# A change to a kernel

A Trainium2 kernel in Tile. Each change is traced through the code before it is run; then its result is given, and at the end why.

## The inputs

From the reference program:

~~~python
D_MODEL = 1024
BATCH = 1
SEQ = 1024
DEPTH = 1
CHUNK = 64
LEFT_CHUNKS = 8
BAND = (LEFT_CHUNKS + 1) * CHUNK
Q_BLOCK = 128
EPS = 1e-6
NEG = -1e30
A_HEADS = 8
A_HEAD_DIM = 64
A_WIDTH = A_HEADS * A_HEAD_DIM
REL_CLIP = 128
B_HEADS = 4
B_HEAD_DIM = 64
B_V_DIM = 2 * B_HEAD_DIM
B_QK_WIDTH = B_HEADS * 2 * B_HEAD_DIM
B_WIDTH = B_HEADS * B_V_DIM
T5_BUCKETS = 32
T5_MAX_DIST = 128
N_BRANCH = 2
D_FF = 2816
MIX_IN = 3 * A_WIDTH + 2 * B_QK_WIDTH + B_WIDTH + N_BRANCH * D_MODEL
SPLITS = list(np.cumsum([A_WIDTH, A_WIDTH, A_WIDTH, B_QK_WIDTH, B_QK_WIDTH, B_WIDTH]).tolist())
kernel_name = "hybrid_chunk_band_diff_attn_gated_macaron"
_drawn_inputs = setup_inputs
def setup_inputs(seed: int = 0) -> dict:
    key = jax.random.key(seed)
    ks = jax.random.split(key, 24)
    def dense(k, shape, fan_in):
        return jax.random.normal(k, shape, jnp.float32) * (fan_in ** -0.5)
    def gain(k, shape):
        return 1.0 + 0.05 * jax.random.normal(k, shape, jnp.float32)
    L = DEPTH
    return {
        "x": jax.random.normal(ks[0], (BATCH, SEQ, D_MODEL), jnp.float32),
        "ffn1_norm": gain(ks[1], (L, D_MODEL)),
        "ffn1_w_in": dense(ks[2], (L, D_MODEL, 2 * D_FF), D_MODEL),
        "ffn1_w_out": dense(ks[3], (L, D_FF, D_MODEL), D_FF),
        "mix_norm": gain(ks[4], (L, D_MODEL)),
        "w_mix_in": dense(ks[5], (L, D_MODEL, MIX_IN), D_MODEL),
        "b_gate": 0.02 * jax.random.normal(ks[6], (L, N_BRANCH * D_MODEL), jnp.float32),
        "rel_bias_a": 0.1 * jax.random.normal(ks[7], (L, A_HEADS, 2 * REL_CLIP + 1), jnp.float32),
        "lambda_q1": 0.1 * jax.random.normal(ks[8], (L, B_HEAD_DIM), jnp.float32),
        "lambda_k1": 0.1 * jax.random.normal(ks[9], (L, B_HEAD_DIM), jnp.float32),
        "lambda_q2": 0.1 * jax.random.normal(ks[10], (L, B_HEAD_DIM), jnp.float32),
        "lambda_k2": 0.1 * jax.random.normal(ks[11], (L, B_HEAD_DIM), jnp.float32),
        "subln_g": gain(ks[12], (L, B_V_DIM)),
        "t5_bias": 0.1 * jax.random.normal(ks[13], (B_HEADS, T5_BUCKETS), jnp.float32),
        "w_branch_a": dense(ks[14], (L, A_WIDTH, D_MODEL), A_WIDTH),
        "w_branch_b": dense(ks[15], (L, B_WIDTH, D_MODEL), B_WIDTH),
        "w_o": dense(ks[16], (L, D_MODEL, D_MODEL), D_MODEL),
        "ffn2_norm": gain(ks[17], (L, D_MODEL)),
        "ffn2_w_in": dense(ks[18], (L, D_MODEL, 2 * D_FF), D_MODEL),
        "ffn2_w_out": dense(ks[19], (L, D_FF, D_MODEL), D_FF),
        "final_norm": gain(ks[20], (D_MODEL,)),
    }
def setup_inputs(seed=0):
    import zlib
    import numpy as np
    out = dict(_drawn_inputs(seed))
    spreads = {}
    factors = {'b_gate': 8.0,
     'rel_bias_a': 8.0,
     'lambda_k1': 8.0,
     'lambda_q2': 8.0,
     'subln_g': 3.158,
     't5_bias': 2.675,
     'ffn2_norm': 3.146}
    for name, (base, spread) in spreads.items():
        noise = np.random.default_rng([zlib.crc32(name.encode()), seed]).standard_normal(out[name].shape)
        drawn = base * np.exp(spread * noise) if base else spread * noise
        out[name] = __import__('jax').numpy.asarray(drawn.astype(out[name].dtype))
    for name, factor in factors.items():
        out[name] = (out[name] * factor).astype(out[name].dtype)
    return out
~~~

## The kernel

This version passes the check below. Parts that the changes do not touch are left out, as marked.

~~~python
import math
from contextlib import ExitStack
import concourse.bass as bass
import concourse.tile as tile
from concourse import mybir
from concourse.masks import make_identity
from concourse._compat import with_exitstack
F32 = mybir.dt.float32
F32R = mybir.dt.float32r
AF = mybir.ActivationFunctionType
ALU = mybir.AluOpType
PSUM = bass.MemoryType.PSUM
DRAM = bass.MemoryType.DRAM
P = 128
S = 1024
D = 1024
NT = S // P
KT = D // P
HALF = 512
FF = 2816
NF = FF // P
NK = NF // 2
# ... lines 23 to 25 left out
EPS = 1e-6
BIG = 1e30
LAMBDA_INIT = 0.8 - 0.6 * math.exp(0.0)
QA, KA, VA, QB, KB, VB, GATE = 0, 512, 1024, 1536, 2048, 2560, 3072
T5_RUNS = [
    (-1023, -91, 15), (-90, -64, 14), (-63, -46, 13), (-45, -32, 12),
    (-31, -23, 11), (-22, -16, 10), (-15, -12, 9), (-11, -8, 8),
    (-7, -7, 7), (-6, -6, 6), (-5, -5, 5), (-4, -4, 4), (-3, -3, 3),
    (-2, -2, 2), (-1, -1, 1), (0, 0, 0), (1, 1, 17), (2, 2, 18), (3, 3, 19),
    (4, 4, 20), (5, 5, 21), (6, 6, 22), (7, 7, 23), (8, 11, 24),
# ... lines 36 to 42 stand in the diff
EB = 1152
@with_exitstack
def hybrid_layer_kernel(ctx, tc, x, ffn1_norm, ffn1_w_in, ffn1_w_out, mix_norm, w_mix_in,
                        b_gate, rel_bias_a, lambda_q1, lambda_k1, lambda_q2, lambda_k2,
                        subln_g, t5_bias, w_branch_a, w_branch_b, w_o, ffn2_norm,
                        ffn2_w_in, ffn2_w_out, final_norm, out):
    nc = tc.nc
    x, out = x[0], out[0]
    w_mix = w_mix_in[0]
    const = ctx.enter_context(tc.tile_pool(name="const", bufs=1))
    small = ctx.enter_context(tc.tile_pool(name="small", bufs=4))
    sb = ctx.enter_context(tc.tile_pool(name="sb", bufs=1))
    dram = ctx.enter_context(tc.tile_pool(name="dram", bufs=1, space=DRAM))
    def big(shape, name, dtype=F32R):
        return sb.tile(shape, dtype, tag="big", bufs=14, name=name)
    def raw_tile(shape, name="raw", dtype=F32):
        return sb.tile(shape, dtype, tag="raw", bufs=RAW, name=name)
    def unit(shape, name="unit"):
        return sb.tile(shape, F32R, tag="w", bufs=WU, name=name)
    def temp(shape, name="temp"):
        return sb.tile(shape, F32, tag="f", bufs=TF, name=name)
    def wtemp(shape, name, dtype=F32):
        return sb.tile(shape, dtype, tag="t", bufs=TT, name=name)
    def branch_unit(shape, name):
        return wtemp(shape, name, F32R)
    ident = const.tile([P, P], F32, name="ident")
    make_identity(nc, ident)
    junk = const.tile([P, HALF], mybir.dt.bfloat16, name="junk")
    neg_half = const.tile([P, 1], F32, name="neg_half")
    nc.vector.memset(neg_half, -0.5)
    def split(src, hi, lo, scale=None, on_pool=False):
        if scale is None:
            nc.scalar.copy(out=hi, in_=src)
        else:
            nc.scalar.activation(out=hi, in_=src, func=AF.Copy, scale=scale)
        h = hi.bitcast(F32)
        if scale is None:
            (nc.gpsimd if on_pool else nc.vector).tensor_tensor(out=lo, in0=src, in1=h, op=ALU.subtract)
        else:
            nc.vector.scalar_tensor_tensor(out=lo, in0=src, scalar=scale, in1=h,
                                           op0=ALU.mult, op1=ALU.subtract)
    def split_units(src, make=unit, on_pool=False):
        hi, lo = (make(list(src.shape), n) for n in ("whi", "wlo"))
        split(src, hi, lo, on_pool=on_pool)
        return hi, lo
    def add(out_, a, b, op=ALU.add):
        nc.vector.tensor_tensor(out=out_, in0=a, in1=b, op=op)
    def w_cols(w, c0, n, k0=0, nk=KT):
        return w.rearrange("(k p) f -> p k f", p=P)[:, k0:k0 + nk, c0:c0 + n]
    def load(src, tile_):
        nc.sync.dma_start(out=tile_, in_=src)
        return tile_
    def move(eng, dst, src):
        eng.dma_start(out=dst.bitcast(F32), in_=src.bitcast(F32))
    def mm3(ps, a, b, first, last, shared=False):
        nc.tensor.matmul(ps, a[0], b[0], start=first, stop=False, skip_group_check=shared)
        nc.tensor.matmul(ps, a[0], b[1], start=False, stop=False, skip_group_check=shared)
        nc.tensor.matmul(ps, a[1], b[0], start=False, stop=last, skip_group_check=shared)
    def load_gain(g, eng=nc.gpsimd):
# ... lines 102 to 109 stand in the diff
        return [xt[:, :HALF], xt[:, HALF:]]
    def store_rows(dst, xt):
        for d in range(2):
            nc.sync.dma_start(out=dst[:, d * HALF:(d + 1) * HALF], in_=xt[d])
    def rstd_row(xt):
        ssq = small.tile([P, 2], F32, tag="ssq", name="ssq")
        for d in range(2):
            nc.scalar.activation(out=junk, in_=xt[d], func=AF.Square,
                                 scale=D ** -0.5, accum_out=ssq[:, d:d + 1])
        v = small.tile([P, 1], F32, tag="v", name="v")
        nc.vector.scalar_tensor_tensor(out=v, in0=ssq[:, 0:1], scalar=EPS, in1=ssq[:, 1:2],
                                       op0=ALU.add, op1=ALU.add)
        return rsqrt(v)
# ... lines 123 to 168 stand in the diff
            add(t[name], a, b, ALU.subtract)
            return t[name]
        def get(name):
            if name == "T1":
                diff("T1", blocks["B12"], blocks["B11"])
            elif name == "T2":
                diff("T2", blocks["B22"], t["T1"])
            elif name == "T3":
# ... lines 177 to 183 stand in the diff
            self.ps, self.shape, self.sink, self.held, self.chains = ps, shape, sink, {}, {}
        def acc(self, m):
            name = PRODUCTS[m][2]
            first = name not in self.chains
            if first:
                n = math.prod(self.shape[1:])
                full = self.ps.tile([P, HALF], F32, tag="mm", bufs=6, name="prod")[:, :n]
                self.chains[name] = (full if len(self.shape) == 2 else
                                     full.rearrange("p (a b) -> p a b", a=self.shape[1]))
            return self.chains[name], first
        def after(self, m, p):
            def hold(name):
                self.held[name] = temp(self.shape, name)
                nc.scalar.copy(out=self.held[name], in_=p)
            def give(name, th, blk):
                h = self.held[name]
                add(h, p, h)
                self.sink(th, blk, h)
            if m in (0, 1, 3):
                hold(("c11", "c22", None, "c12")[m])
            elif m == 2:
                give("c11", 0, 0)
            elif m < 6:
# ... lines 207 to 242 stand in the diff
    def ffn_in(w_in, u, ps, extra=None):
        silu, hid = [], {}
        def put(name, i, src):
            nc.sync.dma_start(out=h_ops[name][i], in_=src)
        def hidden(j, th):
            i, odd = j // 2, j % 2
            if (th, odd) != (1, 0):
                put(("A11", "A22" if th else "A12")[odd], i, hid[j, th])
            if not (odd and th):
                return
            a11, a21, a12, a22 = (hid.pop(k) for k in ((j - 1, 0), (j - 1, 1), (j, 0), (j, 1)))
            s1, s2 = temp([P, HALF], "hs1"), temp([P, HALF], "hs2")
            add(s1, a21, a22)
            put("S1", i, s1)
            add(a21, a11, a21, ALU.subtract)
            put("S3", i, a21)
            add(s2, s1, a11, ALU.subtract)
# ... lines 260 to 301 stand in the diff
            for j0 in range(i0, i1, n):
                r = min(n, i1 - j0)
                b = raw_tile([P, 2, HALF], name) if n == 2 else big([P, 4, HALF], name, F32)
                nc.sync.dma_start(out=b[:, :r], in_=wv[int(name[1]) - 1][
                    :, j0:j0 + r, (int(name[2]) - 1) * HALF:int(name[2]) * HALF])
# ... lines 307 to 375 stand in the diff
    x_mix = drams(NT, [P, D], "xx")
    q_d = drams(8, [2, P, S], "q", F32R)
    k_d = drams(8, [2, P, S], "k", F32R)
    v_d = drams(2, [S, 2 * HALF], "v", F32R)
    g_d = drams(2 * KT, [P, S], "g")
    ta_d = drams(KT, [P, S], "ta")
    diag_a = dram.tile([A_HEADS, P, EA], F32, name="diag_a")
    diag_b = dram.tile([B_HEADS, P, EB], F32, name="diag_b")
    rows = lambda a: [a[t * P:(t + 1) * P, :] for t in range(NT)]
    gsub = const.tile([P, 1], F32, name="gsub")
    bg = const.tile([P, 16], F32, name="bg")
    neg_lam = const.tile([P, 1], F32, name="neg_lam")
    lams = []
    def setup(ps):
        def stage(shape, name):
            return sb.tile(shape, F32, tag="gain", bufs=1, name=name)
# ... lines 392 to 407 left out
        trb = ps.tile([P, 4, P], F32, tag="tr", bufs=2, name="trb")
# ... lines 409 to 412 left out
        def write_rows(diag, heads, length, src, e0, e1):
            r = P // heads
            for c in range(heads):
                nc.gpsimd.dma_start(out=diag[:, c * r:(c + 1) * r, e0:e1], in_=src)
# ... lines 417 to 422 left out
        tb = small.tile([P, 32], F32, tag="tb", bufs=1, name="tb")
        nc.gpsimd.dma_start(out=tb, in_=spread(t5_bias, B_HEADS, 32))
        for e0, e1 in ((0, EB - HALF), (EB - HALF, EB)):
            eb = stage([P, EB - HALF], "eb")
            for lo, hi, b in T5_RUNS:
                i0, i1 = max(lo + 1023, e0), min(hi + 1024, e1)
                if i0 < i1:
# ... lines 430 to 446 stand in the diff
            rw = [load(w_cols(w_mix, c0, HALF, 2 * r, 2), raw_tile([P, 2, HALF])) for r in range(4)]
            gets = [weight_ops({"B11": rw[q][:, :, :256], "B12": rw[q][:, :, 256:],
                                "B21": rw[2 + q][:, :, :256], "B22": rw[2 + q][:, :, 256:]},
                               [P, 2, 256]) for q in range(2)]
            def make_sink(a):
                def sink(th, blk, ap):
                    for s in range(2):
                        o = sb.tile([P, HALF], F32R, tag="f", bufs=TF, name="vo")
                        if br == 0:
                            hi = bass.AP(o.tensor, o.offset, [o.ap[0], [256, 2], [192, 2], [1, 64]])
                            lo = bass.AP(o.tensor, o[:, 64:65].offset, [o.ap[0], [256, 2], [64, 2], [1, 64]])
                            src = ap[:, s, :].rearrange("p (a b d) -> p a b d", a=2, b=2)
                        else:
                            hi, lo = (o.rearrange("p (h c d) -> p h c d", h=2, c=2)[:, :, c, :] for c in range(2))
                            src = ap[:, s, :].rearrange("p (h d) -> p h d", h=2)
                        split(src, hi, lo)
                        t = 4 * th + 2 * a + s
                        move(nc.sync, v_d[br][t * P:(t + 1) * P, blk * HALF:(blk + 1) * HALF], o)
                return sink
            ch = [Combine(ps, [P, 2, 256], make_sink(a)) for a in range(2)]
            for ms in ((0, 1), (2, 3), (4, 5), (6,)):
                ops = {}
                for a in range(2):
                    for m in ms:
                        an, bn, _ = PRODUCTS[m]
                        if a == 0:
                            ops[m] = [g(bn) for g in gets]
                        acc, first = ch[a].acc(m)
                        for s in range(2):
                            c = slice((2 * a + s) * P, (2 * a + s + 1) * P)
                            for k in range(4):
                                mm3(acc[:, s, :], [v[:, k, c] for v in u2[an]],
                                    [v[:, k % 2, :] for v in ops[m][k // 2]],
# ... lines 480 to 525 stand in the diff
    with tc.tile_pool(name="ps2", bufs=1, space=PSUM) as ps:
        e1, e2 = (small.tile([P, 1], F32, tag="le", bufs=2, name="le") for _ in range(2))
        nc.scalar.activation(out=e1, in_=lams[0], func=AF.Exp)
        nc.scalar.activation(out=e2, in_=lams[1], func=AF.Exp)
        nc.vector.tensor_tensor(out=e2, in0=e2, in1=e1, op=ALU.subtract)
        nc.vector.tensor_scalar(out=neg_lam, in0=e2, scalar1=-LAMBDA_INIT, scalar2=None, op0=ALU.add)
        def load_qkv(n):
            qs, ks, kl = (big([P, 2, S], name) for name in ("qs", "ks", "kl"))
            for c in range(2):
                half = slice(64 * c, 64 * c + 64)
                move(nc.sync, qs[half], q_d[n][c].rearrange("(h p) s -> p h s", p=64))
                for v, kt in enumerate((ks, kl)):
                    move(nc.sync, kt[half], k_d[n][v].rearrange("(h p) s -> p h s", p=64))
            vt = big([P, NT, 256], "vt")
# ... lines 540 to 634 left out
                wr = load(w_cols(w_branch_a[0], jj * 256, 256, 0, 4), sb.tile([P, 4, 256], F32, tag="gain", bufs=1, name="wa"))
# ... lines 636 to 646 left out
        def jobs_b(hb, filler):
            ctx_ = {}
            def job(i):
# ... lines 650 to 701 left out
                dg = small.tile([P, P], F32, tag="dg", bufs=3, name="dg")
                nc.gpsimd.tensor_tensor(out=dg, in0=ident, in1=rsqrt(v).to_broadcast([P, P]), op=ALU.mult)
                yield
                tr = ps.tile([P, 4, P], F32, tag="pt", bufs=2, name="try")
                nc.tensor.matmul(tr[:, 0, :], o1, dg, start=True, stop=True)
                c = slice(i * P, (i + 1) * P)
                split(tr[:, 0, :], y[:, 0, c], y[:, 1, c], scale=gsub)
            return [job(i) for i in range(NT)]
        jobs, nbs = [], []
        for pr in range(4):
            jobs += jobs_a(pr)
        filler = branch_a()
        due = [0]
        for hb in range(4):
            jobs += jobs_b(hb, filler)
        run(jobs)
# ... lines 718 to 770 stand in the diff
            o = raw_tile([P, D], "o")
            r = rstd_row(xt)
            for d in range(2):
                c = slice(d * HALF, (d + 1) * HALF)
                nc.vector.scalar_tensor_tensor(out=o[:, c], in0=xt[d], scalar=r, in1=gain_f[:, c],
                                               op0=ALU.mult, op1=ALU.mult)
                nc.sync.dma_start(out=out[t * P:(t + 1) * P, c], in_=o[:, c])
        def early2():
            for t in range(4):
                finish2(t, halves(load(x_part[t], raw_tile([P, D], "xt"))))
# ... lines 781 to 787 stand in the diff
_OUTS = [((1, S, D), 'float32')]
def kernel(**inputs):
    import numpy as _np
    import concourse.bacc as _bacc
    import concourse.tile as _tile
    from concourse import mybir as _mybir
    from concourse.bass_utils import run_bass_kernel_spmd as _run
    nc = _bacc.Bacc("TRN2", target_bir_lowering=False, num_devices=1)
    arrays, args = {}, []
    for name in _INS:
        a = _np.ascontiguousarray(inputs[name])
        arrays[f"in_{name}_dram"] = a
        args.append(nc.dram_tensor(f"in_{name}_dram", a.shape, _mybir.dt.from_np(a.dtype), kind="ExternalInput").ap())
    for i, (shape, dtype) in enumerate(_OUTS):
# ... lines 802 to 808 left out
~~~

## The check

Each version is built for the chip and then run in the instruction-level simulator with its race detector on. The run must end, and the outputs must be finite and agree with the reference within bounds. A version can fail by a data race, a semaphore race, a deadlock, NaN or inf, wrong values, a read of memory that it has not written, or a refusal by the build. The simulator fills memory that was never written with NaN and refuses most reads of bytes that still belong to an earlier tile. Tile gives a tile its slot at its first write; tiles of one tag take their slots in the order in which the code first writes them, while other ready work may be reordered; a deadlock over slots is found when the kernel is built.

## Change 1, to the kernel above

~~~diff
--- before.py
+++ after.py
@@ -36,7 +36,6 @@
     (12, 15, 25), (16, 22, 26), (23, 31, 27), (32, 45, 28), (46, 128, 29),
 ]
 RAW, WU, TF, TT = 6, 18, 10, 3
-SPARE = ("T3", "N4", "B22")
 WA = 640
 EA = 768
 WB = 1024
@@ -102,8 +101,8 @@
         t = sb.tile([P, D], F32, tag="gain", bufs=1, name="gain")
         eng.dma_start(out=t, in_=g.partition_broadcast(P))
         return t
-    def rsqrt(v):
-        r = small.tile([P, 1], F32, tag="r", name="r")
+    def rsqrt(v, tag="r", bufs=4):
+        r = small.tile([P, 1], F32, tag=tag, bufs=bufs, name="r")
         nc.gpsimd.tensor_tensor(out=r, in0=v, in1=neg_half, op=ALU.pow)
         return r
     def halves(xt):
@@ -123,46 +122,54 @@
     PRODUCTS = (("A11", "B11", "q"), ("S1", "T1", "r"), ("A12", "B21", "s"), ("S2", "T2", "q"),
                 ("S4", "B22", "r"), ("S3", "T3", "q"), ("A22", "N4", "q"))
     U_OPS = ("A11", "A12", "S1", "S2", "S3", "S4", "A22")
-    def new_u():
-        return {n: tuple(big([P, 4, HALF], f"{n}{c}") for c in "hl") for n in U_OPS}
-    def norm_pair(pr, xt, gain, u, ps, on_vector=False):
-        diag = []
-        for h in range(2):
-            r = rstd_row(xt[h])
-            dg = small.tile([P, P], F32, tag="dg", bufs=3, name="dg")
-            nc.vector.tensor_scalar(out=dg, in0=ident, scalar1=r, scalar2=None, op0=ALU.mult)
-            diag.append(dg)
-            for d in range(2):
-                c = slice(d * HALF, (d + 1) * HALF)
-                (nc.vector if on_vector else nc.gpsimd).tensor_tensor(
-                    out=xt[h][d], in0=xt[h][d], in1=gain[:, c], op=ALU.mult)
-        c = slice(pr * P, (pr + 1) * P)
-        def block(h, d):
+    def new_u(names):
+        return {n: tuple(big([P, 4, HALF], f"{n}{c}") for c in "hl") for n in names}
+    class Row:
+        def __init__(self, x):
+            self.x = x
+            self.ssq = small.tile([P, 2], F32, tag="rsq", bufs=10, name="rsq")
+        def take(self, d, gain, eng=nc.gpsimd):
+            nc.scalar.activation(out=junk, in_=self.x[d], func=AF.Square, scale=D ** -0.5,
+                                 accum_out=self.ssq[:, d:d + 1])
+            eng.tensor_tensor(out=self.x[d], in0=self.x[d], in1=gain[:, d * HALF:(d + 1) * HALF], op=ALU.mult)
+        def factor(self):
+            v = small.tile([P, 1], F32, tag="v", name="v")
+            nc.vector.scalar_tensor_tensor(out=v, in0=self.ssq[:, 0:1], scalar=EPS, in1=self.ssq[:, 1:2],
+                                           op0=ALU.add, op1=ALU.add)
+            self.r = rsqrt(v, "rr", 10)
+        def diag(self):
+            self.dg = small.tile([P, P], F32, tag="dg", bufs=3, name="dg")
+            nc.vector.tensor_scalar(out=self.dg, in0=ident, scalar1=self.r, scalar2=None, op0=ALU.mult)
+        def block(self, d, ps):
             tr = ps.tile([P, 4, P], F32, tag="tr", bufs=2, name="tr")
             for k in range(4):
-                nc.tensor.matmul(tr[:, k, :], xt[h][d][:, k * P:(k + 1) * P], diag[h],
-                                 start=True, stop=True)
+                nc.tensor.matmul(tr[:, k, :], self.x[d][:, k * P:(k + 1) * P], self.dg, start=True, stop=True)
             return tr
-        def put(name, src, on_pool=False):
-            hi, lo = u[name]
-            split(src, hi[:, :, c], lo[:, :, c], on_pool=on_pool)
+    def put(u, name, t, src, on_pool=False):
+        hi, lo = (v[:, :, t * P:(t + 1) * P] for v in u[name])
+        split(src, hi, lo, on_pool=on_pool)
+    def norm0(t, row0, u, ps):
+        row0.diag()
+        for d, name in enumerate(("A11", "A12")):
+            put(u, name, t, row0.block(d, ps))
+    def norm1(t, row0, row1, u, ps):
+        row1.diag()
+        row0.diag()
         a21 = temp([P, 4, P], "a21")
-        nc.scalar.copy(out=a21, in_=block(1, 0))
-        a22 = block(1, 1)
+        nc.scalar.copy(out=a21, in_=row1.block(0, ps))
+        a22 = row1.block(1, ps)
         s1 = temp([P, 4, P], "s1")
         add(s1, a22, a21)
-        put("A22", a22)
-        a11 = block(0, 0)
-        put("A11", a11)
+        put(u, "A22", t, a22)
+        a11 = row0.block(0, ps)
         s2, s3, s4 = (temp([P, 4, P], f"s{n}") for n in (2, 3, 4))
         add(s2, s1, a11, ALU.subtract)
         add(s3, a11, a21, ALU.subtract)
-        a12 = block(0, 1)
-        put("A12", a12)
+        a12 = row0.block(1, ps)
         add(s4, a12, s2, ALU.subtract)
-        for n, s in (("S1", s1), ("S2", s2), ("S4", s4), ("S3", s3)):
-            put(n, s, n in ("S4", "S3"))
-    def weight_ops(blocks, shape, on_pool=()):
+        for n, v in (("S1", s1), ("S2", s2), ("S4", s4), ("S3", s3)):
+            put(u, n, t, v, n in ("S4", "S3"))
+    def weight_ops(blocks, shape):
         t = {}
         def diff(name, a, b):
             t[name] = wtemp(shape, name)
@@ -177,7 +184,7 @@
                 diff("T3", blocks["B22"], blocks["B12"])
             elif name == "N4":
                 diff("N4", blocks["B21"], t["T2"])
-            return split_units(t[name] if name in t else blocks[name], on_pool=name in on_pool)
+            return split_units(t[name] if name in t else blocks[name])
         return get
     class Combine:
         def __init__(self, ps, shape, sink):
@@ -207,36 +214,40 @@
                 give(*(("c12", 0, 1), ("c22", 1, 1))[m - 4])
             else:
                 self.sink(1, 0, p)
-    def weights(w, c1, c2, on_pool=()):
-        r1, r2 = (load(w_cols(w, c, P), raw_tile([P, KT, P])) for c in (c1, c2))
-        return weight_ops({"B11": r1[:, :4], "B21": r1[:, 4:], "B12": r2[:, :4], "B22": r2[:, 4:]},
-                          [P, 4, P], on_pool)
     later = []
     def flush():
         while later:
             later.pop()()
-    def strassen_t(get, u, ps, make_sink, pieces=1):
-        n = HALF // pieces
-        ops = {}
-        for piece in range(pieces):
-            c = slice(piece * n, (piece + 1) * n)
-            ch = Combine(ps, [P, n], make_sink(piece * n, n))
-            def product(m, c=c, ch=ch):
-                an, bn, _ = PRODUCTS[m]
-                if bn not in ops:
-                    ops[bn] = get(bn)
-                acc, first = ch.acc(m)
-                for k in range(4):
-                    mm3(acc, [v[:, k, :] for v in ops[bn]], [v[:, k, c] for v in u[an]],
-                        first and k == 0, k == 3, not first)
-                ch.after(m, acc)
-            for m in range(len(PRODUCTS) - 1):
-                product(m)
-                if m == 0:
+    class Pair:
+        def __init__(self, w, c1, c2, u, ps, sink):
+            self.w, self.c, self.u = w, (c1, c2), u
+            self.sums = Combine(ps, [P, HALF], sink)
+            self.todo = list(range(len(PRODUCTS)))
+        def product(self, m, get):
+            an, bn, _ = PRODUCTS[m]
+            w = get(bn)
+            acc, first = self.sums.acc(m)
+            for k in range(4):
+                mm3(acc, [v[:, k, :] for v in w], [v[:, k, :] for v in self.u[an]],
+                    first and k == 0, k == 3, not first)
+            self.sums.after(m, acc)
+        def load(self, n):
+            return load(w_cols(self.w, self.c[n], P), raw_tile([P, KT, P]))
+        def head(self):
+            r1 = self.load(0)
+            get = weight_ops({"B11": r1[:, :4], "B21": r1[:, 4:]}, [P, 4, P])
+            for m in (0, 2):
+                self.product(m, get)
+                self.todo.remove(m)
+        def rest(self):
+            r1, r2 = (self.load(n) for n in range(2))
+            get = weight_ops({"B11": r1[:, :4], "B21": r1[:, 4:], "B12": r2[:, :4], "B22": r2[:, 4:]},
+                             [P, 4, P])
+            for n, m in enumerate(self.todo[:-1]):
+                self.product(m, get)
+                if n == 0:
                     flush()
-            later.append(lambda product=product: product(len(PRODUCTS) - 1))
-            if piece < pieces - 1:
-                yield
+            later.append(lambda: self.product(self.todo[-1], get))
     def run_all(gen):
         for _ in gen:
             pass
@@ -260,42 +271,42 @@
             put("S2", i, s2)
             add(a12, a12, s2, ALU.subtract)
             put("S4", i, a12)
-        for j in range(NF):
+        def make_sink(j):
+            keep = {}
+            def sink(th, blk, ap):
+                if blk == 0:
+                    dst = temp([P, HALF], "gate") if th else ap
+                    silu.append(nc.scalar.activation(out=dst, in_=ap, func=AF.Silu))
+                    ap = dst
+                keep[th, blk] = ap
+                if (th, 0) in keep and (th, 1) in keep:
+                    hid[j, th] = h = keep[th, 1]
+                    nc.vector.tensor_tensor(out=h, in0=h, in1=keep[th, 0], op=ALU.mult)
+                    hidden(j, th)
+            return sink
+        pairs = [Pair(w_in, j * P, FF + j * P, u, ps, make_sink(j)) for j in range(NF)]
+        for p in pairs[:3]:
+            p.head()
+            yield
+        for j, p in enumerate(pairs):
             if j == 4 and extra:
                 with tc.issue_after(silu[-1].ins):
                     extra(ps)
-            def make_sink(c0, n, j=j):
-                keep = {}
-                def sink(th, blk, ap):
-                    if blk == 0:
-                        dst = temp([P, n], "gate") if th else ap
-                        silu.append(nc.scalar.activation(out=dst, in_=ap, func=AF.Silu))
-                        ap = dst
-                    keep[th, blk] = ap
-                    if (th, 0) in keep and (th, 1) in keep:
-                        h = keep[th, 1]
-                        if n == HALF:
-                            hid[j, th] = h
-                        elif (j, th) not in hid:
-                            hid[j, th] = temp([P, HALF], "hid")
-                        nc.vector.tensor_tensor(out=h if n == HALF else hid[j, th][:, c0:c0 + n], in0=h,
-                                                in1=keep[th, 0], op=ALU.mult)
-                        if c0 + n == HALF:
-                            hidden(j, th)
-                return sink
-            yield from strassen_t(weights(w_in, j * P, FF + j * P, () if j else SPARE),
-                                  u, ps, make_sink, 1 if j else 2)
-    OUT_PRODUCTS = (("A11", "B11", "q", 0, 0, False), ("S1", "T1", "r", 1, 1, False),
-                    ("S2", "T2", "q", 0, 1, False), ("S4", "B22", "r", 0, 1, True),
-                    ("S3", "T3", "q", 1, 1, True), ("A12", "B21", "s", 0, 0, True),
-                    ("A22", "N4", "q", 1, 0, True))
-    BLOCK_LOADS = {(0, 0): (("B11", 0, 8),), (0, 1): (("B11", 8, 11), ("B12", 0, 4)),
-                   (0, 3): (("B12", 4, 8),), (0, 7): (("B12", 8, 11),),
-                   (1, 0): (("B22", 0, 4),), (1, 4): (("B22", 4, 8),), (1, 8): (("B22", 8, 11),),
-                   (3, 0): (("B21", 0, 4),), (3, 4): (("B21", 4, 8),), (3, 8): (("B21", 8, 11),)}
-    def ffn_out(w_out, x_src, x_dst, ps, early, late):
+            p.rest()
+    OUT = {"P1": ("A11", "B11", "q", 0, 0), "P2": ("A12", "B21", "s", 0, 0), "P3": ("S4", "B22", "r", 0, 1),
+           "P4": ("A22", "N4", "q", 1, 0), "P5": ("S1", "T1", "r", 1, 1), "P6": ("S2", "T2", "q", 0, 1),
+           "P7": ("S3", "T3", "q", 1, 1)}
+    FFN_ORDER = ("P1", "P5", "P6", "P3", "P7", "P2", "P4")
+    WO_ORDER = ("P1", "P2", "P6", "P5", "P3", "P7", "P4")
+    FFN_LOADS = {(0, 0): (("B11", 0, 8),), (0, 1): (("B11", 8, 11), ("B12", 0, 4)),
+                 (0, 3): (("B12", 4, 8),), (0, 7): (("B12", 8, 11),),
+                 (1, 0): (("B22", 0, 4),), (1, 4): (("B22", 4, 8),), (1, 8): (("B22", 8, 11),),
+                 (3, 0): (("B21", 0, 4),), (3, 4): (("B21", 4, 8),), (3, 8): (("B21", 8, 11),)}
+    WO_LOADS = {(0, 0): (("B11", 0, 4), ("B21", 0, 4), ("B12", 0, 4), ("B22", 0, 4))}
+    def out_projection(w_out, operand, order, loads, scale, x_src, x_dst, ps, early, mid, late):
         wv = w_out.rearrange("(i two p) d -> two p i d", two=2, p=P)
-        blocks, banks, begun = {}, {}, set()
+        nk = wv.shape[2]
+        blocks, banks, begun, complete = {}, {}, set(), set()
         rows = [[[None, None] for _ in range(4)] for _ in range(2)]
         def load_block(name, i0, i1):
             n = 2 if name == "B11" else 4
@@ -307,69 +318,95 @@
                 for i in range(r):
                     blocks[name, j0 + i] = b[:, i, :]
         def weight(name, i):
-            if name in ("T1", "T2"):
-                t = blocks["B11", i]
-                add(t, blocks["B12" if name == "T1" else "B22", i], t, ALU.subtract)
+            b11, b12, b21, b22 = (blocks.get((n, i)) for n in ("B11", "B12", "B21", "B22"))
+            if order == WO_ORDER and name == "T2":
+                add(b11, b12, b11, ALU.subtract)
+                t2 = wtemp([P, HALF], "T2")
+                add(t2, b22, b11, ALU.subtract)
+                add(b21, b21, t2, ALU.subtract)
+                return t2
+            if order == FFN_ORDER and name in ("T1", "T2"):
+                add(b11, b12 if name == "T1" else b22, b11, ALU.subtract)
             elif name == "T3":
-                t = blocks["B12", i]
-                add(t, blocks["B22", i], t, ALU.subtract)
-            else:
-                t = blocks["B21" if name == "N4" else name, i]
-            return t
+                add(b12, b22, b12, ALU.subtract)
+            return {"B11": b11, "T1": b11, "T2": b11, "B21": b21, "N4": b21, "B22": b22, "T3": b12}[name]
         def prepare(th, dh):
             for t in range(4):
-                if th == 0:
-                    if t % 2 == 0 and rows[0][t][1 - dh] is None:
-                        xu = big([P, 2, 2, HALF], "x", F32)
-                        for n in range(4):
-                            rows[0][t + n // 2][n % 2] = xu[:, n // 2, n % 2, :]
-                elif dh:
-                    rows[1][t][1] = temp([P, HALF], "xc")
-                elif t % 2 == 0:
-                    xu = raw_tile([P, 2, HALF], "xc")
-                    rows[1][t][0], rows[1][t + 1][0] = xu[:, 0, :], xu[:, 1, :]
-        for m, (an, bn, chain, th, dh, done) in enumerate(OUT_PRODUCTS):
+                if th:
+                    rows[1][t][dh] = sb.tile([P, HALF], F32, tag="w", bufs=WU, name="xc")
+                elif t % 2 == 0 and rows[0][t][1 - dh] is None:
+                    xu = big([P, 2, 2, HALF], "x", F32)
+                    for n in range(4):
+                        rows[0][t + n // 2][n % 2] = xu[:, n // 2, n % 2, :]
+                load(x_src[4 * th + t][:, dh * HALF:(dh + 1) * HALF], rows[th][t][dh])
+        for m, name in enumerate(order):
+            an, bn, chain, th, dh = OUT[name]
             first = chain not in banks
             c = slice(dh * HALF, (dh + 1) * HALF)
             if first:
                 banks[chain] = [ps.tile([P, HALF], F32, tag=tag, bufs=n, name="po") for tag, n in
                                 (("mm", 6), ("mm", 6)) + ((("mm", 6),) * 2 if chain == "q" else (("tr", 2),) * 2)]
-            for i in range(NK):
-                if (m, i) in BLOCK_LOADS:
-                    for args in BLOCK_LOADS[m, i]:
-                        load_block(*args)
-                if m:
-                    ha = temp([P, HALF], "ha")
-                else:
-                    if i % 4 == 0:
-                        h4 = big([P, 4, HALF], "ha", F32)
-                    ha = h4[:, i % 4, :]
-                a = split_units(load(h_ops[an][i], ha))
+            for i in range(nk):
+                for args in loads.get((m, i), ()):
+                    load_block(*args)
+                a = split_units(operand(an, i))
                 w = split_units(weight(bn, i))
-                if bn == "B21":
-                    n4 = blocks["B21", i]
-                    add(n4, n4, blocks["B11", i], ALU.subtract)
+                if order == FFN_ORDER and bn == "B21":
+                    add(blocks[bn, i], blocks[bn, i], blocks["B11", i], ALU.subtract)
                 for t in range(4):
                     mm3(banks[chain][t], [v[:, t * P:(t + 1) * P] for v in a], w,
-                        first and i == 0, i == NK - 1, not first)
+                        first and i == 0, i == nk - 1, not first)
                 if m == 0 and i == 0:
                     flush()
-                if i == 5 and (th, dh) not in begun:
+                if i == (nk - 1) // 2 and (th, dh) not in begun:
                     begun.add((th, dh))
                     prepare(th, dh)
-                    for t in range(4):
-                        load(x_src[4 * th + t][:, c], rows[th][t][dh])
+            done = (th, dh) not in [OUT[o][3:] for o in order[m + 1:]]
             for t in range(4):
                 xt = rows[th][t][dh]
-                nc.vector.scalar_tensor_tensor(out=xt, in0=banks[chain][t], scalar=0.5, in1=xt,
+                nc.vector.scalar_tensor_tensor(out=xt, in0=banks[chain][t], scalar=scale, in1=xt,
                                                op0=ALU.mult, op1=ALU.add)
                 if done and not th:
                     nc.sync.dma_start(out=x_dst[t][:, c], in_=xt)
-            if m == 5:
-                early()
-        late(rows[1])
+            if done:
+                complete.add((th, dh))
+                if th == 0 and (0, 1 - dh) in complete:
+                    early()
+                elif th:
+                    (mid if dh else late)(rows[1])
     def drams(n, shape, name, dtype=F32):
         return [dram.tile(shape, dtype, name=f"{name}{i}") for i in range(n)]
+    def stored(name, i):
+        if name != "A11":
+            return load(h_ops[name][i], temp([P, HALF], "ha"))
+        if i % 4 == 0:
+            stored.tile = big([P, 4, HALF], "ha", F32)
+        return load(h_ops[name][i], stored.tile[:, i % 4, :])
+    def renorm(x_dst, gain, u, ps, projection):
+        row0, row1 = [], []
+        def early():
+            u.update(new_u(("A11", "A12")))
+            for t in range(4):
+                row0.append(Row(halves(load(x_dst[t], raw_tile([P, D], "xt")))))
+            for t in range(4):
+                for d in range(2):
+                    row0[t].take(d, gain)
+                row0[t].factor()
+                norm0(t, row0[t], u, ps)
+        def mid(rows):
+            for t in range(4):
+                row1.append(Row(rows[t]))
+                nc.sync.dma_start(out=x_dst[4 + t][:, HALF:], in_=rows[t][1])
+                row1[t].take(1, gain)
+        def late(rows):
+            u.update(new_u([n for n in U_OPS if n not in u]))
+            for t in range(4):
+                nc.sync.dma_start(out=x_dst[4 + t][:, :HALF], in_=rows[t][0])
+                row1[t].take(0, gain)
+                row1[t].factor()
+                next(projection, None)
+                norm1(t, row0[t], row1[t], u, ps)
+        return early, mid, late
     h_ops = {n: drams(NK, [P, HALF], f"h{n}") for n in U_OPS}
     x_part = drams(NT, [P, D], "xp")
     x_mid = drams(NT, [P, D], "xm")
@@ -430,17 +467,24 @@
                     negate(eb[:, i0 - e0:i1 - e0], tb[:, b:b + 1].to_broadcast([P, i1 - i0]))
             write_rows(diag_b, B_HEADS, EB, eb[:, :e1 - e0], e0, e1)
     with tc.tile_pool(name="ps1", bufs=1, space=PSUM) as ps:
-        u = new_u()
+        u = new_u(U_OPS)
+        gain = load_gain(ffn1_norm[0], nc.scalar)
         ffn1 = ffn_in(ffn1_w_in[0], u, ps, setup)
-        for pr in range(4):
-            xt = [raw_tile([P, D], "xt") for _ in range(2)]
-            for h in range(2):
-                load(rows(x)[pr + 4 * h], xt[h])
-            if pr == 0:
-                gain = load_gain(ffn1_norm[0], nc.scalar)
-            norm_pair(pr, [halves(v) for v in xt], gain, u, ps, pr == 0)
-            if pr == 1:
-                next(ffn1)
+        row0, row1 = [], []
+        for t in range(4):
+            row0.append(Row(halves(load(rows(x)[t], raw_tile([P, D], "xt")))))
+            for d in range(2):
+                row0[t].take(d, gain, nc.gpsimd if t in (1, 2) else nc.vector)
+            row0[t].factor()
+            norm0(t, row0[t], u, ps)
+        for t in range(4):
+            next(ffn1, None)
+            row1.append(Row([sb.tile([P, HALF], F32, tag="w", bufs=WU, name="xt") for _ in range(2)]))
+            for d in range(2):
+                load(rows(x)[4 + t][:, d * HALF:(d + 1) * HALF], row1[t].x[d])
+                row1[t].take(d, gain)
+            row1[t].factor()
+            norm1(t, row0[t], row1[t], u, ps)
         run_all(ffn1)
         u2 = {}
         def project_v(br, c0):
@@ -480,46 +524,39 @@
                                     first and s == 0 and k == 0, k == 3, not (first and s == 0))
                         ch[a].after(m, acc)
         def qk_sink(n):
-            def make_sink(c0, w):
-                def sink(th, blk, ap):
-                    hi = sb.tile([P, w], F32R, tag="f", bufs=TF, name="qkh")
-                    own = (th, blk) != (1, 0)
-                    lo = ap if own else temp([P, w], "qkl")
-                    split(ap, hi, lo, scale=-0.125 if blk == 0 else None)
-                    lo = lo.bitcast(F32R)
-                    for c, v in enumerate((hi, lo)):
-                        move(nc.sync, (k_d if blk else q_d)[n][c, :, th * HALF + c0:th * HALF + c0 + w], v)
-                return sink
-            return make_sink
+            def sink(th, blk, ap):
+                hi = sb.tile([P, HALF], F32R, tag="f", bufs=TF, name="qkh")
+                own = (th, blk) != (1, 0)
+                lo = ap if own else temp([P, HALF], "qkl")
+                split(ap, hi, lo, scale=-0.125 if blk == 0 else None)
+                lo = lo.bitcast(F32R)
+                for c, v in enumerate((hi, lo)):
+                    move(nc.sync, (k_d if blk else q_d)[n][c, :, th * HALF:(th + 1) * HALF], v)
+            return sink
         def gate_sink(j):
-            def make_sink(c0, w):
-                def sink(th, blk, ap):
-                    dst = ap if (th, blk) != (1, 0) else temp([P, w], "sig")
-                    nc.scalar.activation(out=dst, in_=ap, func=AF.Sigmoid, bias=bg[:, KT * blk + j:KT * blk + j + 1])
-                    nc.sync.dma_start(out=g_d[KT * blk + j][:, th * HALF + c0:th * HALF + c0 + w], in_=dst)
-                return sink
-            return make_sink
+            def sink(th, blk, ap):
+                dst = ap if (th, blk) != (1, 0) else temp([P, HALF], "sig")
+                nc.scalar.activation(out=dst, in_=ap, func=AF.Sigmoid, bias=bg[:, KT * blk + j:KT * blk + j + 1])
+                nc.sync.dma_start(out=g_d[KT * blk + j][:, th * HALF:(th + 1) * HALF], in_=dst)
+            return sink
         def mixer_in():
+            pairs = []
             for n in range(8):
                 q0, k0 = (QA, KA) if n < 4 else (QB, KB)
-                yield from strassen_t(weights(w_mix, q0 + (n % 4) * P, k0 + (n % 4) * P, () if n else SPARE),
-                                      u2, ps, qk_sink(n), 1 if n else 2)
-                if n < 2:
+                pairs.append(Pair(w_mix, q0 + (n % 4) * P, k0 + (n % 4) * P, u2, ps, qk_sink(n)))
+            pairs += [Pair(w_mix, GATE + j * P, GATE + D + j * P, u2, ps, gate_sink(j)) for j in range(KT)]
+            for p in pairs[:4]:
+                p.head()
+                yield
+            for n, p in enumerate(pairs):
+                p.rest()
+                if n in (3, 4):
                     flush()
-                    project_v(n, (VA, VB)[n])
-            for j in range(KT):
-                yield from strassen_t(weights(w_mix, GATE + j * P, GATE + D + j * P), u2, ps, gate_sink(j))
+                    project_v(n - 3, (VA, VB)[n - 3])
         gain = load_gain(mix_norm[0])
-        def late1(rows1):
-            for t, xt in enumerate(rows1):
-                store_rows(x_mid[4 + t], xt)
-            u2.update(new_u())
-            for t, xt in enumerate(rows1):
-                norm_pair(t, [halves(load(x_mid[t], raw_tile([P, D], "xt"))), xt], gain, u2, ps)
-                if t == 1:
-                    next(mix)
         mix = mixer_in()
-        ffn_out(ffn1_w_out[0], rows(x), x_mid, ps, lambda: None, late1)
+        out_projection(ffn1_w_out[0], stored, FFN_ORDER, FFN_LOADS, 0.5, rows(x), x_mid, ps,
+                       *renorm(x_mid, gain, u2, ps, mix))
         run_all(mix)
         flush()
     ys = []
@@ -718,53 +755,35 @@
         for _ in filler:
             pass
     with tc.tile_pool(name="ps3", bufs=1, space=PSUM) as ps:
-        def cols(v, g):
-            return v.rearrange("p (h c) -> p h c", h=2)[:, :, g * 256:(g + 1) * 256]
-        m0 = [big([P, 4, HALF], f"m0{c}") for c in "hlhl"]
-        m1 = [big([P, 4, HALF], f"m0{c}") for c in "hlhl"]
-        ms = [[], []]
+        mo = {n: big([P, 4, HALF], f"m{n}", F32) for n in U_OPS}
         for jj in range(KT // 2):
             wr = load(w_cols(w_branch_b[0], jj * 256, 256, 0, 4), raw_tile([P, 4, 256]))
-            for j in (2 * jj, 2 * jj + 1):
-                w = split_units(wr[:, :, (j % 2) * P:(j % 2 + 1) * P], branch_unit)
-                for g in range(2):
-                    gl = load(cols(g_d[KT + j], g), temp([P, 2, 256], "gl"))
-                    ta = load(cols(ta_d[j], g), temp([P, 2, 256], "tA"))
-                    pb = ps.tile([P, HALF], F32, tag="mm", bufs=6, name="pb").rearrange("p (h c) -> p h c", h=2)
+            for odd in range(2):
+                j = 2 * jj + odd
+                w = split_units(wr[:, :, odd * P:(odd + 1) * P], branch_unit)
+                for th in range(2):
+                    c = slice(th * HALF, (th + 1) * HALF)
+                    gl = load(g_d[KT + j][:, c], temp([P, HALF], "gl"))
+                    ta = load(ta_d[j][:, c], temp([P, HALF], "tA"))
+                    pb = ps.tile([P, HALF], F32, tag="mm", bufs=6, name="pb")
                     for k in range(4):
-                        mm3(pb, [v[:, k, :] for v in w], [cols(ys[4 + k][:, v, :], g) for v in range(2)],
-                            k == 0, k == 3)
+                        mm3(pb, [v[:, k, :] for v in w], [ys[4 + k][:, v, c] for v in range(2)], k == 0, k == 3)
                     nc.vector.tensor_tensor(out=gl, in0=pb, in1=gl, op=ALU.mult)
-                    nc.vector.tensor_tensor(out=gl, in0=gl, in1=ta, op=ALU.add)
-                    m = ([m0[2 * (j // 4) + c][:, j % 4, :] for c in range(2)] if g == 0 else
-                         [m1[2 * (j // 4) + c][:, j % 4, :] for c in range(2)])
-                    split(gl.rearrange("p h c -> p (h c)"), *m)
-                    ms[g].append(m)
+                    if (odd, th) == (0, 1):
+                        a21 = ta
+                    else:
+                        m = mo["A12" if odd and not th else "A22" if odd else "A11"][:, jj, :]
+                    add(a21 if (odd, th) == (0, 1) else m, gl, ta)
+            a11, a12, a22, s1, s2, s3, s4 = (mo[n][:, jj, :] for n in ("A11", "A12", "A22", "S1", "S2", "S3", "S4"))
+            add(s1, a21, a22)
+            add(s2, s1, a11, ALU.subtract)
+            nc.gpsimd.tensor_tensor(out=s3, in0=a11, in1=a21, op=ALU.subtract)
+            nc.gpsimd.tensor_tensor(out=s4, in0=a12, in1=s2, op=ALU.subtract)
         gain = load_gain(ffn2_norm[0])
         u3 = {}
         ffn2 = ffn_in(ffn2_w_in[0], u3, ps)
-        for g in range(2):
-            toks = [2 * g + 4, 2 * g, 2 * g + 5, 2 * g + 1]
-            xt = {t: load(x_mid[t], raw_tile([P, D], "xt")) for t in toks}
-            for dh in range(2):
-                c = slice(dh * HALF, (dh + 1) * HALF)
-                for group in ([toks] if (g, dh) != (1, 1) else [toks[:2], toks[2:]]):
-                    po = {t: ps.tile([P, HALF], F32, tag="mm", bufs=6, name="po") for t in group}
-                    for k in range(KT):
-                        w = split_units(load(w_o[0][k * P:(k + 1) * P, c], wtemp([P, HALF], "wr")))
-                        for t in group:
-                            n = 2 * (t // 4) + t % 2
-                            mm3(po[t], [v[:, n * P:(n + 1) * P] for v in ms[g][k]], w, k == 0, k == KT - 1)
-                    for t in group:
-                        nc.vector.tensor_tensor(out=xt[t][:, c], in0=po[t], in1=xt[t][:, c], op=ALU.add)
-                        if dh == 1:
-                            nc.sync.dma_start(out=x_mix[t], in_=xt[t])
-                            if t < 4:
-                                if not u3:
-                                    u3.update(new_u())
-                                norm_pair(t, [halves(xt[t]), halves(xt[t + 4])], gain, u3, ps)
-                                if t == 3:
-                                    next(ffn2)
+        out_projection(w_o[0], lambda n, i: mo[n][:, i, :], WO_ORDER, WO_LOADS, 1.0, x_mid, x_mix, ps,
+                       *renorm(x_mix, gain, u3, ps, ffn2))
         run_all(ffn2)
         gain_f = load_gain(final_norm)
         def finish2(t, xt):
@@ -781,7 +800,8 @@
         def late2(rows1):
             for t, xt in enumerate(rows1):
                 finish2(4 + t, xt)
-        ffn_out(ffn2_w_out[0], x_mix, x_part, ps, early2, late2)
+        out_projection(ffn2_w_out[0], stored, FFN_ORDER, FFN_LOADS, 0.5, x_mix, x_part, ps,
+                       early2, lambda rows1: None, late2)
 _INS = ['x', 'ffn1_norm', 'ffn1_w_in', 'ffn1_w_out', 'mix_norm', 'w_mix_in', 'b_gate', 'rel_bias_a',
         'lambda_q1', 'lambda_k1', 'lambda_q2', 'lambda_k2', 'subln_g', 't5_bias', 'w_branch_a',
         'w_branch_b', 'w_o', 'ffn2_norm', 'ffn2_w_in', 'ffn2_w_out', 'final_norm']
~~~

### Trace

1. The diff, hunk by hunk:
 - `SPARE` goes. `rsqrt` takes a tag and bufs.
 - `new_u(names)` replaces `new_u()`. Class `Row` uses tags `rsq` and `rr` (10 bufs each), `dg` (3) and PSUM `tr` (2). `norm0` writes A11 and A12; `norm1` writes the other five operands.
 - `weight_ops` loses `on_pool`. `strassen_t` becomes `Pair` with `head` (products 0 and 2) and `rest`, using tags raw, w, t, f and `mm`.
 - `ffn_in`: three heads with a yield each, then all rests.
 - `ffn_out` becomes `out_projection`, with two orders and early, mid and late callbacks. Row tiles of th 1 move to tag `w`.
 - `stored` and `renorm` are new.
 - ps1 start: rows 0 to 3 in raw, rows 4 to 7 in `w`, with `next(ffn1, None)` between.
 - The sinks lose their piece offsets. `mixer_in` has four heads, and `project_v` moves after pairs 3 and 4.
 - ps3: F32 `mo` operands feed `out_projection` for `w_o`.
 - The last call gets a no-op mid.

2. `rsqrt` and `Row`. `nc.gpsimd.tensor_tensor(out=r, in0=v, in1=neg_half, op=ALU.pow)` keeps its operands, all in SBUF. Eight rows are live per phase, and tags `rsq` and `rr` have 10 slots each. `take` squares x on ScalarE, then multiplies x by gain in place. Tile orders that write after the read, and `ssq` holds the sum before the gain. The diagonal multiplies by `self.r` later, so the normalised value is the same as before.

3. `norm0` and `norm1` operands. For t = 0, `put(u, name, t, ...)` writes columns 0:128 of each operand; for t = 3 it writes 384:512. A11 and A12 are complete after four `norm0` calls. S1, S2, S3, S4 and A22 are complete only after `norm1(3, ...)`. GpSimd split work reads only `temp` tiles s3 and s4 in SBUF, which is legal, since the Trainium skill's PSUM page bars GpSimd from PSUM alone.

4. `Pair.head`. It takes m = 0 (A11 with B11, chain q) and m = 2 (A12 with B21, chain s). `weight_ops` receives only B11 and B21, and neither name enters a `diff`. `after(0)` holds c11, and `after(2)` gives c11 to the sink. `todo` becomes [1, 3, 4, 5, 6]. Could `rest` restart chain q? `acc` finds `"q"` in `self.chains`, so `first` is False at m = 3 and the sum continues. T1 comes at m = 1, before T2 at m = 3. This closes.

5. PSUM for the heads. Three heads leave three q banks open, and each s bank is released after its add. `rest` of pair 0 adds one r bank, making four of six `mm` slots. The mixer has four q banks plus one r, so five. `project_v` runs after pair 3 with a `flush()` first, so no head bank remains. No slot cycle shows.

6. The generator in the ps1 loop. The body is `for p in pairs[:3]: p.head(); yield`, then `for j, p in enumerate(pairs): ... p.rest()`, with no yield in the second loop. The caller is `for t in range(4): next(ffn1, None)` ahead of `norm1(t, ...)`.
 - t = 0: `next` traces pair 0's head and stops at the first yield; `norm1(0)` writes columns 0:128.
 - t = 1: pair 1's head; `norm1(1)` writes 128:256.
 - t = 2: pair 2's head, third yield; `norm1(2)` writes 256:384.
 - t = 3: `next` resumes after the third yield. The slice `[:3]` is exhausted, so control enters the second loop and meets no yield until the function ends.
 So does the whole of `ffn_in` get traced before `norm1(3)`? Yes: 22 `p.rest()` calls run, StopIteration becomes None, and only then are row1[3] and `norm1(3)` traced. The later `run_all(ffn1)` finds an exhausted generator.

7. What the first `rest` reads. `todo[0]` is m = 1, `("S1", "T1", "r")`. `mm3(acc, ..., [v[:, k, :] for v in self.u[an]], ...)` takes all 512 columns of S1 hi and lo. Columns 384:512 have no writer before this read in program order. Could Tile still put `norm1(3)` first? It tracks dependencies in traced order, so the later `put` is a write after a read and must wait for these matmuls. The schedule cannot repair it. S2, S4, S3 and A22 are read the same way at m = 3, 4, 5 and 6.

8. What those bytes hold. `u = new_u(U_OPS)` is the first user of the 14 `big` slots in the kernel: seven names times two tiles. No earlier tile wrote there in the printed lines, so columns 384:512 are never-written SBUF, which the simulator fills with NaN. The read happens at pair 0, product 1.

9. Could the build stop first on slots? `extra(ps)` at j = 4 writes `stage` tiles on tag `gain` with one buf, while row1[3]'s `take` still needs `gain`.
 - `take` waits for its x tiles in `w`, which come after all of `ffn_in`'s w tiles.
 - Those need raw, t, f and mm slots. In the printed lines setup uses `gain`, `tb`, `tr` and small tiles, so the pairs can go ahead while setup waits. `take` then frees `gain`.
 - The `trb` tile precedes `norm1(3)`'s `tr` tiles, but `take` needs no `tr`.
 - Tag f: before the flush, four tiles stay live (hid of 20,0; 20,1; 21,0 and the c22 sum). `norm1(3)` adds five, so nine of ten.
 No cycle follows from the printed lines. Part of setup is left out, so a deadlock is possible but not shown.

10. The same count elsewhere. `late` in `renorm` also calls `next(projection, None)` four times before `norm1(t)`. For `mix` there are four heads and four yields, so all four calls stop at a yield and the rests wait for `run_all(mix)`. For `ffn2` there are three yields, so its fourth call repeats the fault. It comes much later.

11. `out_projection`. In FFN_ORDER, P1 takes four `mm`; P5 takes two `mm` and two `tr`; P2 reuses these after P7. In WO_ORDER, s at P2 is evacuated before r at P5. Sums: (0,0) = P1 + P2; (0,1) = (P1+P6) + (P5+P3); (1,1) = P5 + (P1+P6+P7); (1,0) = all of q. These match Winograd's scheme. `mid` passes `rows[t]` with slot 0 still None and calls `take(1)` only. The list is filled by `prepare(1, 0)` before `late` reads it. In WO_ORDER at P6, b11 becomes B12 − B11, which is T1 for the P5 that follows, and b21 becomes N4 after P2 has used B21. This closes.

12. Weighing. The unwritten columns of S1 are met on every schedule at the first `rest` of the first feed-forward. The ffn2 repeat is later, and a slot deadlock is only possible. The cause met first is the read of memory never written. The forecast is a failure by such a read, at pair 0's S1 product.

Verdict before the run: it reads memory that it has not written, or goes out of bounds (chance of passing: 3 in 100).

### Result

The version read memory that it had not written, or went out of bounds.

~~~text
RuntimeError: Attempt to read data for sbuf tensor S1h_229 (id: 16) accessed memory that's partially uninitialized
~~~

## Trying a fix

Steps 6 to 8 found it. The message's S1h is the hi tile of S1 in `u`, still partly unwritten: the fourth `next(ffn1, None)` traces every `rest`, whose product 1 reads S1, before `norm1(3, ...)` writes columns 384:512. The repair must supply a fourth stop in `ffn_in`; placed there, it also mends step 10's ffn2 repeat.

~~~diff
--- before.py
+++ after.py
@@ -289,4 +289,5 @@
             p.head()
             yield
+        yield
         for j, p in enumerate(pairs):
             if j == 4 and extra:
~~~

The fourth `next` now stops before any `rest`, so `norm1(3)` precedes every read of S1 to S4 and A22, in ffn1 and ffn2. Keeping three heads leaves three gate sums in tag `f`; with five `norm1` tiles that makes eight of ten. Open `q` banks stay at three of six `mm`. `gain` is now used up before `setup` in program order. The remaining risk is a hidden later fault in the reordered projection or a left-out line. Chance of passing: 87 in 100.

The patched version passed the check.

The run confirms that the fourth stop removes the unwritten read and that neither feed-forward hides another checked fault; the patched version was not run on a chip. The patch cures the fault by trace order alone. It keeps all three heads interleaved with `norm1` and gives up no part of the change. The feared fault in the reordered projection or a left-out line did not show. The try says that the repair "must supply a fourth stop in `ffn_in`", which is too strict: leaving out the fourth `next` in the ps1 loop and in `late` of `renorm` would also put `norm1(3, ...)` before the first `rest`. That form was not run.

## Why change 1 failed

The rule is Python's: `next` runs a generator's body up to the following yield, or to its end if none is left. A write traced after a read must wait for it, so the scheduler could not put `norm1(3, ...)` first.

Before the change, `next(ffn1)` was called once, at `pr == 1`. It stopped at the yield between two pieces, and the first piece read only columns 0:256, which `norm_pair` had already written.

By the code's order, a chip would be harmed too (not run): these matmuls would consume whatever the SBUF held.

The trace in hindsight. The forecast was right. Step 6 decided it, and steps 7 and 8 carried it to the tensor the message names. One side remark is false. Step 3 says the GpSimd split work "reads only `temp` tiles s3 and s4": `split` also passes `in1=h`, the bitcast of the high half in a `big` tile. That is SBUF too, so its finding on legality stands. Step 9 rested partly on left-out setup lines; the simulator ran, which settles that no slot deadlock stopped the build. Step 10's second fault, the fourth `next` on `ffn2`, was not reached in the failing run. The patched version lacks it, because both feed-forwards share `ffn_in`.

To carry over. When work is interleaved by calling `next` on a generator, count the calls against the yields. An extra call with a default of None silently traces the rest of the body, so check that every operand it reads is already written in program order.
